# A change to a kernel

A Trainium2 kernel in Tile. Each change is traced through the code before it is run; then its result is given, and at the end why.

## The inputs

From the reference program:

~~~python
D_MODEL = 1024
BATCH = 1
SEQ = 512
DEPTH = 2
HEAD_DIM = 128
N_MEM_TOK = 256
MEM_HEADS = 4
MEM_W = MEM_HEADS * HEAD_DIM
A_GROUPS = ((128, 1), (512, 4), (2048, 16))
N_A_GROUPS = len(A_GROUPS)
A_HEADS = 8
A_W = A_HEADS * HEAD_DIM
B_Q_HEADS = 8
B_KV_HEADS = 2
B_GROUP = B_Q_HEADS // B_KV_HEADS
B_W = B_Q_HEADS * HEAD_DIM
B_KV_W = B_KV_HEADS * HEAD_DIM
MIX_W = A_W
BRANCH_W = MIX_W + MEM_W
IN_A = 3 * N_A_GROUPS * A_W + MEM_W + BRANCH_W
IN_B = B_W + 2 * B_KV_W + MEM_W + BRANCH_W
ROPE_THETA = 500000.0
ROT_DIM_A = HEAD_DIM // 4
AXIAL_THETA = 10000.0
GRID_W = 64
Q_BLOCK = 128
EPS = 1e-6
N_A = (DEPTH + 1) // 2
N_B = DEPTH // 2
kernel_name = 'hybrid_dilated_axial_gqa_encoder'
_drawn_inputs = setup_inputs
def setup_inputs(seed: int = 0) -> dict:
    key = jax.random.key(seed)
    ks = jax.random.split(key, 16)
    nrm = jax.random.normal
    f32 = jnp.float32
    return {
        'x': nrm(ks[0], (BATCH, SEQ, D_MODEL), f32),
        'mem': nrm(ks[1], (BATCH, N_MEM_TOK, D_MODEL), f32),
        'norm_g': 1.0 + 0.01 * nrm(ks[2], (DEPTH, D_MODEL), f32),
        'mem_norm_g': 1.0 + 0.01 * nrm(ks[3], (DEPTH, D_MODEL), f32),
        'w_mem_kv': nrm(ks[4], (DEPTH, D_MODEL, 2 * MEM_W), f32) * D_MODEL ** -0.5,
        'mem_qn_g': 1.0 + 0.01 * nrm(ks[5], (DEPTH, HEAD_DIM), f32),
        'mem_kn_g': 1.0 + 0.01 * nrm(ks[6], (DEPTH, HEAD_DIM), f32),
        'w_out': nrm(ks[7], (DEPTH, BRANCH_W, D_MODEL), f32) * BRANCH_W ** -0.5,
        'w_in_a': nrm(ks[8], (N_A, D_MODEL, IN_A), f32) * D_MODEL ** -0.5,
        'qn_a': 1.0 + 0.01 * nrm(ks[9], (N_A, N_A_GROUPS, HEAD_DIM), f32),
        'kn_a': 1.0 + 0.01 * nrm(ks[10], (N_A, N_A_GROUPS, HEAD_DIM), f32),
        'w_in_b': nrm(ks[11], (N_B, D_MODEL, IN_B), f32) * D_MODEL ** -0.5,
        'qn_b': 1.0 + 0.01 * nrm(ks[12], (N_B, HEAD_DIM), f32),
        'kn_b': 1.0 + 0.01 * nrm(ks[13], (N_B, HEAD_DIM), f32),
    }
def setup_inputs(seed=0):
    import zlib
    import numpy as np
    out = dict(_drawn_inputs(seed))
    spreads = {}
    factors = {'norm_g': 8.0,
     'mem_norm_g': 8.0,
     'mem_qn_g': 8.0,
     'mem_kn_g': 8.0,
     'qn_a': 8.0,
     'kn_a': 8.0,
     'qn_b': 8.0,
     'kn_b': 8.0}
    for name, (base, spread) in spreads.items():
        noise = np.random.default_rng([zlib.crc32(name.encode()), seed]).standard_normal(out[name].shape)
        drawn = base * np.exp(spread * noise) if base else spread * noise
        out[name] = __import__('jax').numpy.asarray(drawn.astype(out[name].dtype))
    for name, factor in factors.items():
        out[name] = (out[name] * factor).astype(out[name].dtype)
    return out
~~~

## The kernel

This version passes the check below. Parts that the changes do not touch are left out, as marked.

~~~python
import math
from contextlib import ExitStack
import numpy as np
import concourse.bass as bass
import concourse.tile as tile
from concourse import mybir
from concourse._compat import with_exitstack
F32 = mybir.dt.float32
F32R = mybir.dt.float32r
AF = mybir.ActivationFunctionType
ALU = mybir.AluOpType
AX = mybir.AxisListType
PSUM = bass.MemoryType.PSUM
DRAM = bass.MemoryType.DRAM
D, S, NM = 1024, 512, 256
EPS = 1e-6
QS = 128 ** -0.5
TCKW = {}
# ... lines 19 to 27 stand in the diff
KEEP = {"T2": 6, "T2b": 4, "O1": 4, "W1": 8, "W2": 9, "W2s": 8, "W1b": 5, "W2b": 8}
class Driver:
    def __init__(self):
        self.slot = 0
        self.urgent = []
        self.bulk = []
        self.after = []
        self.first = []
    def spawn(self, gen, delay=0):
        self.urgent.append([self.slot + delay, gen])
    def later(self, gen, delay=0):
        self.bulk.append([self.slot + delay, gen])
    def late(self, f):
        self.after.append(f)
    def soon(self, f):
        self.first.append(f)
    def _begin(self):
        first, self.first = self.first, []
        for f in first:
# ... lines 47 to 52 left out
    def tick(self, bulk=None):
# ... lines 54 to 58 left out
        n = bulk or BULK
        for t in self.bulk[:ACTIVE]:
# ... lines 61 to 65 left out
        self.after = []
# ... lines 67 to 73 left out
        self.after = []
    def drain(self):
        while self.urgent or self.bulk or self.first:
            self.tick(ACTIVE)
@with_exitstack
def trunk_kernel(ctx: ExitStack, tc: tile.TileContext, x, mem, wall, norm_g, mem_norm_g, gcol,
                 qn_a, kn_a, qn_b, kn_b, ident_d, mask_d, tab_a, tab_b, out):
    nc = tc.nc
    V, A, G, T = nc.vector, nc.scalar, nc.gpsimd, nc.tensor
    pool = ctx.enter_context(tc.tile_pool(name="pool", bufs=1))
    small = ctx.enter_context(tc.tile_pool(name="small", bufs=6))
    psum = ctx.enter_context(tc.tile_pool(name="psum", bufs=4, space=PSUM))
    dram = ctx.enter_context(tc.tile_pool(name="dram", bufs=4, space=DRAM))
    ctx.enter_context(tc.manual_schedule())
    drv = Driver()
    def big(dt=F32, name="big"):
        return pool.tile([128, 2048], dt, tag="big", name=name, bufs=NBIG)
    def m4(dt=F32, name="m4"):
        return pool.tile([128, 1024], dt, tag="m4", name=name, bufs=NM4)
    def s2(dt=F32, name="s2"):
        return pool.tile([128, 512], dt, tag="s2", name=name, bufs=NS2)
# ... lines 95 to 100 left out
    def split(hi, lo, src, act=True):
        if act:
            A.copy(hi, src)
        else:
            V.tensor_copy(hi, src)
        V.tensor_tensor(lo, src, hi.bitcast(F32), ALU.subtract)
# ... lines 107 to 113 left out
    class Weights:
        def __init__(self):
            self.items, self.last, self.need, self.allocs, self.sums = [], [], [], [], []
            d = g = 0
            for c, kind in enumerate(PLAN):
                base = len(self.items)
                if kind in GROUPS:
                    units, nb = GROUPS[kind]
                    for u in range(units):
                        for x in (2 * u, 2 * u + 1):
                            self.items.append((c, "P", x))
                            self.last.append(g + (u + 1) * nb - 1)
                            self.allocs.append(((c, "P", x), d, kind))
# ... lines 127 to 129 left out
                else:
                    n = 1 if kind in ("W1", "W1b") else 2
                    for i, k in enumerate(ORDER):
                        for x in range(n):
                            self.items.append((c, k, x))
                            self.last.append(g)
                            self.need.append(len(self.items))
                            g += 1
                    a = []
                    for k in ("21", "11", "12", "22"):
                        for x in range(n):
                            a.append(((c, k, x), d, kind))
# ... lines 142 to 148 left out
                    for k in ("T1", "T2", "T3", "T4"):
                        for x in range(n):
                            s, t, o = SUMS[k]
                            o = None if n == 1 and k == "T2" else o
                            self.sums.append(((c, k, x), (c, s, x), (c, t, x), o and (c, o, x)))
# ... lines 154 to 163 left out
            for _, s, t, o in self.sums:
# ... lines 165 to 167 left out
            for k, _, _, o in self.sums:
# ... lines 169 to 177 left out
        def alloc(self):
            key, d, kind = self.allocs.pop(0)
            self.live += 1
            self.tile[key] = m4(name="wl")
            self.at[key] = self.g
            return key, d
        def dma(self, most=9):
            while self.allocs and self.allocs[0][1] is not None and self.live < KEEP[self.allocs[0][2]] and most:
# ... lines 186 to 190 left out
        def sum(self, force=False, want=None):
            for n, (key, s, t, o) in enumerate(self.sums[:12]):
# ... lines 193 to 207 left out
                G.tensor_tensor(self.tile[key], self.tile[s], self.tile[t], ALU.subtract)
                self.use(s)
                self.use(t)
                self.sums.pop(n)
                return True
            return False
        def hi(self, force=False):
            i = self.n_hi
            if i >= len(self.items) or not self.ripe(self.items[i], force):
                return False
            if i >= RING and self.last[i - RING] > self.g:
                return False
            self.n_hi += 1
            wh = pool.tile([128, 1024], F32R, tag="wh", name="wh", bufs=RING)
            wo = pool.tile([128, 1024], F32R, tag="wo", name="wo", bufs=RING)
            A.copy(wh, self.tile[self.items[i]])
            self.hi_at.append(self.g)
            self.op.append((wh, wo))
            return True
        def lo(self):
            i = self.n_lo
            self.n_lo += 1
            wh, wo = self.op[i]
            (G if self.items[i][1] in LO_POOL.get(PLAN[self.items[i][0]], "") else V).tensor_tensor(wo, self.tile[self.items[i]], wh.bitcast(F32), ALU.subtract)
            self.lo_done.add(self.items[i])
            self.use(self.items[i])
        def ready(self, n):
            while self.n_lo < n:
                if self.n_hi == self.n_lo:
# ... lines 237 to 241 left out
                    assert self.hi(True), (self.g, key)
                self.lo()
        def advance(self):
            self.g += 1
            if self.n_lo < self.n_hi and self.hi_at[self.n_lo] < self.g:
                self.lo()
            self.sum()
            self.hi()
            self.dma()
            if self.g + 1 < len(self.need):
                self.ready(self.need[self.g + 1])
# ... lines 253 to 256 left out
    W = Weights()
    def chunk(units, nb, group, evac):
        ps = [None] * nb
        for u in range(units):
            w = []
            for h, l in (W.take(), W.take()):
                w += [(h[:, k * 512:(k + 1) * 512], l[:, k * 512:(k + 1) * 512]) for k in range(2)]
            for b in range(nb):
# ... lines 265 to 267 left out
                W.advance()
                if u == units - 1:
                    drv.spawn(evac(b, ps[b]), 2)
                drv.tick()
    n_half = [0]
    PRODUCTS = (("12", 0, True), ("11", 1, True), ("S1", 0, True), ("S2", 1, False), ("S4", 0, False), ("S3", 1, False), ("22", 0, True))
    def s_chunk(n, act, ev, tokens=True, pre=None, half=False):
        units, per = n // 256, 1024 // n
        bank, snap = [None, None], {}
        def keep(name, u, b):
            t = snap[name, u] = s2(name="sn")
            A.copy(t, b)
            yield 1
            if name == "s3":
                c = snap["s5", u]
                G.tensor_tensor(c, t, c, ALU.add)
                yield 2
                yield from ev("22", u, c)
        def add(q, name, u, b):
            t = snap[name, u]
            V.tensor_tensor(t, b, t, ALU.add)
            yield 1
            yield from ev(q, u, t)
        after = ((keep, "z"), (add, "11", "z"), (keep, "s5"), (keep, "s2"), (add, "12", "s2"), (keep, "s3"), (add, "21", "s3"))
        for i, (a, s, fresh) in enumerate(PRODUCTS):
            while a not in act:
                drv.tick()
            if fresh:
                bank[s] = [pj() for _ in range(units)]
            for x in range(units):
                wh, wo = [t.rearrange("p (k c) -> p k c", c=n) for t in W.take()]
                ah, al = act[a][:, 0], act[a][:, 1]
                for b in range(2):
                    if pre and i == x == 0 and b:
                        pre()
                    if half and b:
                        n_half[0] += 1
                        if n_half[0] % half == 0:
                            drv.half()
# ... lines 307 to 315 left out
                W.advance()
                if x == units - 1:
                    f, *arg = after[i]
                    for u in range(units):
                        d = 2 if f is keep else 2 + u + (units == 1 and i == 6)
                        drv.spawn(f(*arg, u, bank[s][u]), d)
                drv.tick()
    def rstd_of(ss, n):
        r = sm(n, "rstd")
        e = sm(n, "mse")
        G.tensor_scalar(e, ss, EPS, None, ALU.add)
        G.tensor_tensor(r, e, half[:, 0:n], ALU.pow)
# ... lines 328 to 338 left out
    A.activation(small.tile([128, 1], F32, tag="sm1", name="warm"), half[:, 0:1], AF.Exp)
    class Act:
        def __init__(self, n):
            per = 1024 // n
            self.tiles = [[m4(F32R, "act").rearrange("p (k t) -> p k t", k=per) for _ in range(8 // per)] for _ in range(2)]
            self.part = [[t[:, k] for t in ts for k in range(per)] for ts in self.tiles]
# ... lines 345 to 347 left out
    def norm_1(xb, both=False):
        ss = sm(2, "ss")
        for j in range(2):
            jk = s2(name="sq")
            if both and j:
                V.tensor_tensor_reduce(jk, xb[j], xb[j], 1.0 / 1024.0, 0.0, ALU.mult, ALU.add, ss[:, j:j + 1])
            else:
                A.activation(jk, xb[j], AF.Square, scale=1.0 / 32.0, accum_out=ss[:, j:j + 1])
        r, e = sm(1, "rstd"), sm(1, "mse")
        G.tensor_tensor(e, ss[:, 0:1], ss[:, 1:2], ALU.add)
        return rstd_of(e, 1)
    def norm_2(xb, r, row, js=(0, 1)):
        for j in js:
            V.scalar_tensor_tensor(xb[j], xb[j], r, row[j], ALU.mult, ALU.mult)
    def turn4(src, hi, lo, mid=None):
        p = at("xT")
        for k in range(4):
            T.transpose(p[:, k * 128:(k + 1) * 128], src[:, k * 128:(k + 1) * 128], ident)
        if mid:
            mid()
        split(hi, lo, p.rearrange("p (k t) -> p k t", k=4))
    def norm_3(xb, dst, c0, j):
        cs = slice(c0, c0 + 128)
        turn4(xb[j], dst.block(0, j, cs), dst.block(1, j, cs))
    def nat(b):
        return lambda act, p, k: act.part[p][k][:, b * 128:(b + 1) * 128]
    NAT = [nat(b) for b in range(4)]
    def proj_t(act, sels, evac):
        def group(w, u, b, p):
            for k in range(4):
                kk = 4 * u + k
                mm3(p, sels[b](act, 0, kk), sels[b](act, 1, kk), w[k][0], w[k][1], kk == 0, kk == 7)
        chunk(2, len(sels), group, evac)
    def put_h(H, k, c, src, *mid):
        if k not in H:
# ... lines 383 to 403 stand in the diff
            jk = small.tile([128, 128], F32, tag="junk", name="junk", bufs=2)
            A.activation(jk, p[:, j * 128:(j + 1) * 128], AF.Square, scale=QS, accum_out=ss[:, j:j + 1])
        return rstd_of(ss, n)
    def head_mul(p, r, n=4, dst=None):
        xn = (s2(name="xn") if dst is None else dst).rearrange("p (a b) -> p a b", a=4)
        V.tensor_tensor(xn[:, 0:n], p.rearrange("p (a b) -> p a b", a=4)[:, 0:n],
                        r[:, 0:n, None].to_broadcast([128, n, 128]), ALU.mult)
        return xn
    def transpose4(xn, n=4):
        p = at("qT")
        for j in range(n):
            T.transpose(p[:, j * 128:(j + 1) * 128], xn[:, j, :], ident)
        return p.rearrange("p (a b) -> p a b", a=4)
    gq_m = [gc[:, 6 + i:7 + i] for i in range(2)]
# ... lines 418 to 440 stand in the diff
        t = [m4(name="m") for _ in range(2)]
# ... lines 442 to 450 stand in the diff
        norm_2(t[0], n[0], rows["m"])
        yield 1
        norm_2(t[1], n[1], rows["m"])
        M = Act(NM)
        for b in range(2):
            for j in range(2):
                norm_3(t[b], M, b * 128, j)
            yield 1
        Ms[layer] = M
    def put_norm(q, gain, hi, lo):
        drv.late(lambda: A.activation(hi, q, AF.Copy, scale=gain))
        drv.soon(lambda: V.scalar_tensor_tensor(lo, q, gain, hi.bitcast(F32), ALU.mult, ALU.subtract))
        yield 1
    def mem_kv(layer, M):
        kt_ = [m4(F32R, "kmT").rearrange("p (h t) -> p h t", h=4) for _ in range(2)]
        vt_ = [m4(F32R, "vm").rearrange("p (b e) -> p b e", b=2) for _ in range(2)]
        def ev_k(b, p):
            r = head_sq(p)
            yield 1
            xn = head_mul(p, r)
            yield 1
            q = transpose4(xn)
            cs = slice(b * 128, (b + 1) * 128)
            yield from put_norm(q, gk_m[layer], kt_[0][:, :, cs], kt_[1][:, :, cs])
        def ev_v(b, p):
            A.copy(vt_[0][:, b], p)
            yield 1
            V.tensor_tensor(vt_[1][:, b], p, vt_[0][:, b].bitcast(F32), ALU.subtract)
# ... lines 479 to 485 stand in the diff
                yield 1
            for k, f, late in stages:
                if 0 <= t - k < n:
                    if late:
# ... lines 490 to 497 stand in the diff
            sp = sc[i] = at("sm").rearrange("p (b k) -> p b k", b=2)
            for j in range(2):
                cs = slice((2 * b2 + j) * 128, (2 * b2 + j + 1) * 128)
                mm3(sp[:, j, :], qm[h // 2][0][:, h % 2, cs], qm[h // 2][1][:, h % 2, cs], km[0][:, h, :], km[1][:, h, :], True, True)
        def top(i):
            pr[i] = (sm(2, "nmm"), sm(2, "denm"), s2(name="pm").rearrange("p (b k) -> p b k", b=2))
            V.tensor_reduce(pr[i][0], sc[i], axis=AX.X, op=ALU.max, negate=True)
        def exps(i):
            nm, den, pp = pr[i]
            sp = sc.pop(i)
            for j in range(2):
                A.activation(pp[:, j], sp[:, j], AF.Exp, bias=nm[:, j:j + 1], accum_out=den[:, j:j + 1])
        def scale(i):
            _, den, pp = pr[i]
            rd = sm(2, "rdm")
# ... lines 513 to 515 left out
        def turn(i):
            pp = pr.pop(i)[2]
            pt2 = m4(F32R, "pmT").rearrange("p (a k q) -> p a k q", a=2, k=2)
# ... lines 519 to 523 left out
        def hi(i):
            A.copy(pts[i][0], tp[i])
        def lo(i):
            V.tensor_tensor(pts[i][1], tp.pop(i), pts[i][0].bitcast(F32), ALU.subtract)
        def pv(i):
            h, b2 = divmod(i, 2)
            p = pts.pop(i)
            if b2 == 0:
                oo[h] = at("om")
            for k in range(2):
                hs = slice(h * 128, (h + 1) * 128)
                mm3(oo[h][:, b2 * 256:b2 * 256 + 256], vm[0][:, k, hs], vm[1][:, k, hs], p[0][:, k], p[1][:, k],
                    k == 0, k == 1)
        def out_(i):
            h, b2 = divmod(i, 2)
            if b2:
                os = put(h)
# ... lines 541 to 547 stand in the diff
                cs = slice(b * 128, (b + 1) * 128)
                while any(y is None for y in ys):
                    drv.tick()
                for k in range(4):
                    mm3(p, ys[k][0][:, cs], ys[k][1][:, cs], w[k][0], w[k][1], k == 0, k == 3)
            def ev(b, p, n=n):
                V.tensor_tensor(acc[b][n], p, acc[b][n], ALU.add)
                yield 1
                while (n, b) not in done:
# ... lines 557 to 563 stand in the diff
            if g < 2:
                yf[g] = [m4(name="yf") for _ in range(2)]
# ... lines 566 to 580 stand in the diff
                    return
                E.tensor_tensor(t, t, o, ALU.mult)
                yield 1
                tv = t.rearrange("p (h t) -> p h t", h=2)
                A.copy(yt[j][0][:, :, ts], tv)
                yield 1
                V.tensor_tensor(yt[j][1][:, :, ts], tv, yt[j][0][:, :, ts].bitcast(F32), ALU.subtract)
                y_done.add((g, i, j))
                if {(2, 0, j), (2, 1, j)} <= y_done:
                    for k in range(2):
                        ys[2 * j + k] = (yt[j][0][:, k], yt[j][1][:, k])
            s_chunk(256, H, ev, tokens=False, half=half)
        def prep_y():
            def wait(*gi):
                while not {(g, i, j) for g, i in gi for j in range(2)} <= y_done:
                    yield 1
            def put(k, src):
                t = big(F32R, "y" + k)
                for j in range(2):
                    js = slice(j * 512, (j + 1) * 512)
                    lo = t[:, 1024 + j * 512:1024 + (j + 1) * 512]
                    A.copy(t[:, js], src[j])
                    (G if k in Y_POOL else V).tensor_tensor(lo, src[j], t[:, js].bitcast(F32), ALU.subtract)
                YW[k] = t.rearrange("p (a k t) -> p a k t", a=2, k=4)
            while None in yf:
                yield 1
            a11, a21, a12, a22 = [[yf[g][j][:, i * 512:(i + 1) * 512] for j in range(2)] for g in range(2) for i in range(2)]
            yield from wait((1, 0))
            put("12", a12)
            yield 1
            yield from wait((0, 0))
            put("11", a11)
            yield 1
            yield from wait((0, 1), (1, 1))
            s1 = [s2(name="ys") for _ in range(2)]
            s2_ = [s2(name="ys") for _ in range(2)]
            for j in range(2):
                V.tensor_tensor(s1[j], a21[j], a22[j], ALU.add)
            for j in range(2):
                (V if Y2 == 0 else G).tensor_tensor(s2_[j], s1[j], a11[j], ALU.subtract)
            yield 1
            put("S1", s1)
            yield 1
            put("S2", s2_)
            for j in range(2):
                G.tensor_tensor(a12[j], a12[j], s2_[j], ALU.subtract)
            for j in range(2):
                G.tensor_tensor(a21[j], a11[j], a21[j], ALU.subtract)
            yield 1
            for k, src in (("S4", a12), ("S3", a21), ("22", a22)):
                put(k, src)
                yield 1
        return gate, prep_y, YW, ys
    def out_proj(YW, ys, src, evac, tiles, half=False):
        acc, done = {}, set()
        def load():
            for i in range(2):
                for u, t in enumerate(tiles()):
                    nc.sync.dma_start(t, src[2 * i + u])
                    acc[2 * i + u] = halves(t)
                yield 2
        def ev(q, u, t):
            b, n = 2 * (int(q[0]) - 1) + u, int(q[1]) - 1
            while b not in acc:
                yield 1
            V.tensor_tensor(acc[b][n], t, acc[b][n], ALU.add)
            done.add((n, b))
        drv.spawn(load(), ACC_AT)
        s_chunk(512, YW, ev, half=half)
        out_rest(ys, acc, done, evac)
    xv = x.rearrange("(p c) d -> c p d", c=4)
    xt = [m4(name="x") for _ in range(4)]
    rows = {}
    nc.scalar.dma_start(ident, ident_d)
    row0 = m4(name="row0")[0:1, :]
    nc.sync.dma_start(row0, norm_g[0:1, :])
    rows["x0"] = halves(row0)
    for c, n in enumerate(XW):
        nc.sync.dma_start(xt[c], xv[c])
        W.dma(n)
    tabA = s2(name="tabA")[:, 0:256].rearrange("p (b c d) -> p b c d", b=2, c=4)
    grA = s2(name="grA")[:, 0:192].rearrange("p (s c) -> p s c", s=6)
    nc.sync.dma_start(gc, gcol)
    nc.sync.dma_start(mask, mask_d)
    nc.sync.dma_start(tabA, tab_a.rearrange("p (b c d) -> p b c d", b=2, c=4))
    nc.sync.dma_start(grA[:, 0:3], qn_a[0:1, :, 0:32].to_broadcast([128, 3, 32]))
    nc.sync.dma_start(grA[:, 3:6], kn_a[0:1, :, 0:32].to_broadcast([128, 3, 32]))
    H, H2 = {}, {}
    xb = [halves(t) for t in xt]
    nst = {}
# ... lines 671 to 679 stand in the diff
        V.tensor_tensor(gk, gc[:, 0:3], gc[:, 3:6], ALU.mult)
        V.tensor_scalar(gk, gk, QS, None, ALU.mult)
        V.tensor_scalar(gc[:, 6:8], gc[:, 6:8], QS, None, ALU.mult)
        V.memset(gk[0:32, :], 1.0)
        V.tensor_scalar(grA[:, 0:3], grA[:, 0:3], QS, None, ALU.mult)
        yield 1
        for cs_ in range(2):
            G.tensor_tensor(ropeA[:, cs_], tabA[:, cs_, :, None, :].to_broadcast([128, 4, 6, 32]),
                            grA[:, None].to_broadcast([128, 4, 6, 32]), ALU.mult)
            yield 1
    first = row_bank("x0", WARM)
# ... lines 691 to 711 stand in the diff
    def ev_v0(q, u, t):
        i, j = int(q[0]) - 1, int(q[1]) - 1
        nc.sync.dma_start(v0w[2 * i + u][:, j * 512:(j + 1) * 512], t)
        yield 1
    drv.spawn(mem_norm(0), MEM_AT)
    s_chunk(512, H, ev_v0, pre=second)
    km, vm = mem_kv(0, Ms[0])
    od = dram.tile([12, 128, S], F32, name="od", bufs=1)
    o_done = set()
    def put_od(i, t=None):
        if t is None:
            return s2(name="o")
        nc.sync.dma_start(od[i], t)
        o_done.add(i)
    qm = [[m4(F32R, "qm").rearrange("p (h t) -> p h t", h=2) for _ in range(2)] for _ in range(2)]
    seen = [0]
    def ev_qm(q, u, t):
        i, j = int(q[0]) - 1, int(q[1]) - 1
        r = head_sq(t)
        yield 1
        head_mul(t, r, dst=t)
        yield 1
        p = at("qT")
        for n in range(4):
            T.transpose(p[:, n * 128:(n + 1) * 128], t[:, (n % 2 * 2 + n // 2) * 128:(n % 2 * 2 + n // 2 + 1) * 128], ident)
        p = p.rearrange("p (h t) -> p h t", h=2)
        hi, lo = [v[:, :, i * 256:(i + 1) * 256] for v in qm[j]]
        yield from put_norm(p, gq_m[0], hi, lo)
        seen[0] += 1
    s_chunk(256, H, ev_qm)
# ... lines 742 to 748 stand in the diff
        qs = m4(name="qs").rearrange("p (a t) -> p a t", a=2)
        ks = m4(name="ks").rearrange("p (a t) -> p a t", a=2)
        v12 = m4(name="v12").rearrange("p (b a e) -> p b a e", b=4, a=2)
        n_done = [0]
        def ev(q, u, t):
            i, j = int(q[0]) - 1, int(q[1]) - 1
            b = 2 * i + u
            n, s0 = (2, 4) if j else (4, 0)
            r = head_sq(t, n)
            if j:
                A.copy(v12[:, b], t[:, 256:512].rearrange("p (a e) -> p a e", a=2))
            yield Y[0]
            xn = head_mul(t, r, n, dst=t)
            ta = small.tile([128, 4, 32], F32, tag="ta", name="ta", bufs=2)
            tb_ = small.tile([128, 4, 32], F32, tag="tb", name="tb", bufs=2)
            G.tensor_tensor(ta[:, 0:n], xn[:, 0:n, 0:32], ropeA[:, 0, b, s0:s0 + n], ALU.mult)
            G.tensor_tensor(tb_[:, 0:n], xn[:, 0:n, 0:32], ropeA[:, 1, b, s0:s0 + n], ALU.mult)
            yield Y[1]
            V.tensor_tensor(xn[:, 0:n, 0:16], ta[:, 0:n, 0:16], tb_[:, 0:n, 16:32], ALU.subtract)
            V.tensor_tensor(xn[:, 0:n, 16:32], ta[:, 0:n, 16:32], tb_[:, 0:n, 0:16], ALU.add)
# ... lines 769 to 771 left out
            def put():
                if j:
                    A.activation(ks[:, 0, cs], p[:, 0], AF.Copy, scale=gk[:, 1:2])
                    V.tensor_scalar(ks[:, 1, cs], p[:, 1], gk[:, 2:3], None, ALU.mult)
                else:
                    A.copy(qs[:, :, cs], p[:, 1:3])
                    A.copy(qk0[:, 0].rearrange("p (a c) -> p c a", c=4)[:, b], p[:, 0])
                    V.tensor_scalar(qk0[:, 1].rearrange("p (a c) -> p c a", c=4)[:, b], p[:, 3], gk[:, 0:1], None, ALU.mult)
                n_done[0] += 1
            drv.late(put)
        s_chunk(512, H, ev)
        return qk0, qs, ks, v12, n_done
    MB = 3.0e38
    def attn_a(h, qk0, qs, ks, v12, n_done):
        while n_done[0] < 8:
            yield 1
        st = small.tile([128, 2, 2, 4], F32, tag="st", name="st", bufs=2)
        prob = [m4(name="p").rearrange("p (b k) -> p b k", b=4) for _ in range(2)]
        todo = []
        def exps():
            for o, b, c0, c1 in todo:
                A.activation(prob[o][:, b, c0:c1], prob[o][:, b, c0:c1], AF.Exp, bias=st[:, o, 0, b:b + 1],
                             scale=-1.0, accum_out=st[:, o, 1, b:b + 1])
            todo.clear()
        v0 = s2(name="v0").rearrange("p (b e) -> p b e", b=4)
# ... lines 797 to 800 left out
        G.memset(prob[0][:, 0, 0:64], 0.0)
        G.memset(prob[0][:, 3, 192:256], 0.0)
        for o in range(2):
            new = []
            for b2 in range(2):
                sp = at("sa").rearrange("p (b k) -> p b k", b=2)
                mine = []
                for i in range(2):
                    b = 2 * b2 + i
                    cs = slice(b * 128, (b + 1) * 128)
                    if o == 0:
                        lo, hi = max(0, 128 * b - 64), min(S, 128 * b + 192)
                        c0 = lo - (128 * b - 64)
                        c1 = c0 + hi - lo
                        T.matmul(sp[:, i, c0:c1], qk0[:, 0, cs], qk0[:, 1, lo:hi], start=True, stop=True, skip_group_check=True)
# ... lines 816 to 820 left out
                    mine.append((o, b, c0, c1))
                def top(mine=mine, sp=sp):
                    for i, (o, b, c0, c1) in enumerate(mine):
                        V.tensor_tensor_reduce(prob[o][:, b, c0:c1], sp[:, i, c0:c1], mask[:, o * 256 + c0:o * 256 + c1],
                                               -1.0, MB, ALU.add, ALU.min, st[:, o, 0, b:b + 1])
                drv.late(top)
# ... lines 827 to 854 left out
        A.activation(e, d, AF.Exp)
# ... lines 856 to 860 left out
        V.tensor_tensor(dn, w[:, 0], w[:, 1], ALU.add)
# ... lines 862 to 867 left out
        rs = put_od(h)
# ... lines 869 to 872 left out
        def turn(o):
            pts[o] = m4(name="pT").rearrange("p (k t) -> p k t", k=2)
            for k in range(2):
# ... lines 876 to 878 left out
                drv.late(lambda pt=pt, k=k: A.copy(pts[o][:, k], pt) if k == 0 else V.tensor_copy(pts[o][:, k], pt))
        def pv(o):
# ... lines 881 to 886 left out
            def comb():
                if o:
                    A.copy(rs, oo)
                else:
                    V.tensor_tensor(rs.rearrange("p (b a) -> p b a", b=4), oo.rearrange("p (a b) -> p b a", b=4),
                                    rs.rearrange("p (b a) -> p b a", b=4), ALU.add)
            drv.late(comb)
        scale(1)
        yield Y[6]
        scale(0)
        turn(1)
        yield Y[7]
        turn(0)
        yield Y[8]
        pv(1)
        yield Y[9]
# ... lines 903 to 909 stand in the diff
        else:
            if c == "b":
                drv.spawn(prep_y(), PREP_Y)
            gate(H, *{"m": (8, 0), "a": (0, 1), "b": (4, 2)}[c])
    x1d = dram.tile([4, 128, D], F32, name="x1d", bufs=1)
# ... lines 915 to 938 stand in the diff
    tb_raw = s2(name="tbraw").rearrange("p (c b e) -> p c b e", c=2, b=4)
    nc.sync.dma_start(tb_raw, tab_b.rearrange("p (c b e) -> p c b e", c=2, b=4))
    grB = s2(name="grB")[:, 0:256].rearrange("p (a e) -> p a e", a=2)
    nc.sync.dma_start(grB[:, 0], qn_b.to_broadcast([128, 128]))
    nc.sync.dma_start(grB[:, 1], kn_b.to_broadcast([128, 128]))
    def setup_b():
        V.tensor_scalar(grB[:, 0], grB[:, 0], QS, None, ALU.mult)
        for qk in range(2):
            for cs_ in range(2):
                G.tensor_tensor(ropeB[:, qk, cs_].rearrange("p b (h e) -> p b h e", h=2),
                                tb_raw[:, cs_, :, None, :].to_broadcast([128, 4, 2, 64]),
                                grB[:, qk].rearrange("p (h e) -> p h e", h=2)[:, None].to_broadcast([128, 4, 2, 64]), ALU.mult)
        yield 1
    drv.spawn(setup_b(), SET_B)
    od_b = dram.tile([12, 128, S], F32, name="odb", bufs=1)
    o_done_b = set()
    def put_ob(i, t=None):
        if t is None:
            return s2(name="o")
        nc.sync.dma_start(od_b[i], t)
        o_done_b.add(i)
# ... lines 960 to 964 left out
        return p.rearrange("p (h t) -> p h t", h=2)
    km, vm = mem_kv(1, Ms[1])
    qm_b = [[m4(F32R, "qm").rearrange("p (h t) -> p h t", h=2) for _ in range(2)] for _ in range(2)]
    seen_b = [0]
    def ev_qmb(q, u, t):
        i, j = int(q[0]) - 1, int(q[1]) - 1
        r = head_sq(t)
        yield 1
        head_mul(t, r, dst=t)
        yield 1
        p = turn_h(t)
        hi, lo = [v[:, :, i * 256:(i + 1) * 256] for v in qm_b[j]]
        yield from put_norm(p, gq_m[1], hi, lo)
        seen_b[0] += 1
    s_chunk(256, H2, ev_qmb)
# ... lines 980 to 986 stand in the diff
            return x.rearrange("p (b h e) -> p b h e", b=2, h=2)
# ... lines 988 to 1001 stand in the diff
        drv.late(lambda: A.copy(hi, p))
        drv.soon(lambda: V.tensor_tensor(lo, p, hi.bitcast(F32), ALU.subtract))
        yield 1
    kbT = [m4(F32R, "kbT").rearrange("p (h t) -> p h t", h=2) for _ in range(2)]
    vb = [m4(F32R, "vb").rearrange("p (b e) -> p b e", b=4) for _ in range(2)]
    n_rot = [0]
    def ev_kv(q, u, t):
        i, j = int(q[0]) - 1, int(q[1]) - 1
        if j:
            hi, lo = [v[:, 2 * i:2 * i + 2] for v in vb]
            tv = t.rearrange("p (b e) -> p b e", b=2)
            A.copy(hi, tv)
            yield 1
            V.tensor_tensor(lo, tv, hi.bitcast(F32), ALU.subtract)
        else:
            yield from ev_rot(t, 1, i, *[v[:, :, i * 256:(i + 1) * 256] for v in kbT])
        n_rot[0] += 1
    s_chunk(256, H2, ev_kv, half=HALF.get("kv"))
    qs_b = []
    def attn_b():
# ... lines 1022 to 1028 left out
        def top(i):
            pr[i] = sm(1, "nmb"), sm(1, "denb"), s2(name="pb")
            V.tensor_reduce(pr[i][0], sc[i], axis=AX.X, op=ALU.max, negate=True)
        def exps(i):
            nm, den, pp = pr[i]
            A.activation(pp, sc.pop(i), AF.Exp, bias=nm, accum_out=den)
        def scale(i):
            _, den, pp = pr[i]
            rd = sm(1, "rdb")
            V.reciprocal(rd, den)
            (G if SC_POOL else V).tensor_scalar(pp, pp, rd, 0.5, ALU.mult, ALU.mult)
        def turn(i):
            b2, j = divmod(i, 2)
            pp = pr.pop(i)[2]
            if j == 0:
                pts[b2] = [m4(F32R, "pbT").rearrange("p (k q) -> p k q", k=4) for _ in range(2)]
# ... lines 1045 to 1047 left out
        def hi(i):
            b2, j = divmod(i, 2)
            A.copy(pts[b2][0][:, :, j * 128:(j + 1) * 128], tp[i])
        def lo(i):
            b2, j = divmod(i, 2)
            qs = slice(j * 128, (j + 1) * 128)
            V.tensor_tensor(pts[b2][1][:, :, qs], tp.pop(i), pts[b2][0][:, :, qs].bitcast(F32), ALU.subtract)
# ... lines 1055 to 1062 left out
        def out_(i):
            h, b = divmod(i, 4)
            if b == 1:
                rs[h] = put_ob(h)
            if b % 2:
                A.copy(rs[h][:, (b - 1) * 128:(b + 1) * 128], oo.pop(i))
            if b == 3:
                put_ob(h, rs[h])
        yield from pipeline(32, (0, score, 0), (4, pv, 0), (3, turn, 0), (2, scale, 0), (1, exps, 0),
                            (0, top, 1), (3, hi, 1), (3, lo, 1), (4, out_, 1),
                            ready=lambda i: n_rot[0] >= 8 + i // 16 * 4)
    for kvh in range(2):
        qh, ql = [[m4(F32R, "qb").rearrange("p (h t) -> p h t", h=2) for _ in range(2)] for _ in range(2)]
        def ev_q(q, u, t, qh=qh, ql=ql):
            i, j = int(q[0]) - 1, int(q[1]) - 1
            yield from ev_rot(t, 0, i, *[v[j][:, :, i * 256:(i + 1) * 256] for v in (qh, ql)])
            n_rot[0] += 1
        qs_b.append((qh, ql))
# ... lines 1081 to 1087 stand in the diff
    gate(H2, 4, 2, HALF.get("b"))
    ov = out.rearrange("(p c) d -> c p d", c=4)
    def ev_o2(n, b, o):
        nc.scalar.dma_start(ov[b][:, n * 512:(n + 1) * 512], o[n])
        yield 1
    def acc_b():
        t = big(name="acc")
        return t[:, 0:1024], t[:, 1024:2048]
    out_proj(YW, ys, x1d, ev_o2, acc_b, HALF.get("o"))
    drv.drain()
def _pieces(w):
    k = w.shape[0]
    return w.reshape(k // 256, 2, 128, 512).transpose(0, 2, 1, 3).reshape(k // 256, 128, 1024)
def _quarters(w):
    n = w.shape[1] // 2
    return [w[r * 512:(r + 1) * 512, c * n:(c + 1) * n].reshape(n // 256, 1024 // n, 128, n).transpose(0, 2, 1, 3).reshape(-1, 128, 1024)
            for r, c in ((1, 0), (0, 0), (0, 1), (1, 1))]
def _weights(w_in_a, w_in_b, w_mem_kv, w_out):
    wa, wb = w_in_a[0], w_in_b[0]
    out = []
    def cols(w, *starts, n=512):
        out.append(_pieces(np.concatenate([w[:, s:s + n] for s in starts], axis=1)))
# ... lines 1110 to 1164 left out
def kernel(**inputs):
    import concourse.bacc as _bacc
    from concourse.bass_utils import run_bass_kernel_spmd as _run
    nc = _bacc.Bacc("TRN2", target_bir_lowering=False, num_devices=1, dynamic_dma_scratch_size=SCRATCH)
    arrays, args = {}, []
    for name, a in _arrays(inputs).items():
        a = np.ascontiguousarray(a)
        arrays[f"in_{name}_dram"] = a
        args.append(nc.dram_tensor(f"in_{name}_dram", a.shape, mybir.dt.from_np(a.dtype), kind="ExternalInput").ap())
    args.append(nc.dram_tensor("out_0_dram", (S, D), F32, kind="ExternalOutput").ap())
# ... lines 1175 to 1177 left out
    return r.results[0]["out_0_dram"].reshape(1, S, D)
~~~

## The check

Each version is built for the chip and then run in the instruction-level simulator with its race detector on. The run must end, and the outputs must be finite and agree with the reference within bounds. A version can fail by a data race, a semaphore race, a deadlock, NaN or inf, wrong values, a read of memory that it has not written, or a refusal by the build. The simulator fills memory that was never written with NaN and refuses most reads of bytes that still belong to an earlier tile. Tile gives a tile its slot at its first write; tiles of one tag take their slots in the order in which the code first writes them, while other ready work may be reordered; a deadlock over slots is found when the kernel is built. The race detector takes semaphore waits and drains, with what follows from them, as order. Queue order serves between TensorE's matmuls and transposes, except in the row-tile case below; on another engine it does not order a compute instruction's write after an earlier compute instruction's read, whatever the distance. It also counts as data races, when nothing orders them, two engines on one PSUM bank and 32-partition quadrant, reads included; two matmuls from different row tiles of one tiling mode into one bank and quadrant; and two Pool instructions in which different Q7 cores both read or both write the same 16 partitions, the cores being counted from each operand's start partition. A wait on an engine's compute instruction covers its earlier compute instructions. Most reads of SBUF or PSUM bytes last written under another tensor's name are refused, padding included.

## Change 1, to the kernel above

~~~diff
--- before.py
+++ after.py
@@ -19,9 +19,14 @@
 Y_POOL, Y2 = ("S4", "S3", "22"), 0
 NBIG, NM4, NS2, SCRATCH = 7, 23, 13, 2048
 RING, LEAD = 4, 2
-LO_POOL, XW, BOTH = {"W1b": ("22",)}, (1, 2, 0, 5), True
-BULK, ACTIVE, MEM_AT, SET_AT, WARM, MEM_B, PREP_Y, ACC_AT, PREP_B, HALF, SC_POOL, SET_B = 2, 2, 2, 15, 1, 12, 1, 4, 1, {"a": 3, "b": 3, "o": 3}, False, 11
-G_POOL = (False, True)
+LO_POOL, XW, BOTH = {"W1b": ("22",)}, (1, 2, 0, 5), False
+BULK, ACTIVE, MEM_AT, SET_AT, WARM, MEM_B, PREP_Y, ACC_AT, PREP_B, HALF, SC_POOL, SET_B = 2, 2, 3, 15, 1, 12, 1, 4, 1, {"a": 3, "b": 3, "o": 0}, False, 11
+MEM_STEP = 1, 1
+MEM_D = 4
+PD, W_EARLY = (1, 3, 1), True
+EO = 1, 2, 1, 1, 1
+YB = (1, 2, 1)
+G_POOL = ((), (0, 1))
 Y = [3, 2, 2, 2, 3, 2, 2, 1, 1, 1]
 A_ORDER = "01234567mab"
 PLAN = ["W2"] + ["T2"] * 2 + ["W1", "W2s"] + ["W2" if c.isdigit() else "W1" for c in A_ORDER[1:]] + ["W2"] + ["O1"] * 2 + ["T2b"] * 2 + ["W1b"] * 7 + ["W2b"] + ["O1"] * 2
@@ -383,21 +388,21 @@
             H[k] = big(F32R, "h" + k).rearrange("p (a k t) -> p a k t", a=2, k=4)
         cs = slice(c * 128, (c + 1) * 128)
         turn4(src, H[k][:, 0, :, cs], H[k][:, 1, :, cs], *mid)
-    def sums_h(H, top, low, c, sums):
+    def sums_h(H, top, low, c, sums, d=1):
         (a11, a12), (a21, a22) = top, low
         s1, s2_, s4 = s2(name="xs1"), s2(name="xs2"), s2(name="xs4")
         V.tensor_tensor(s1, a21, a22, ALU.add)
-        yield 1
+        yield d
         put_h(H, "S1", c, s1)
         V.tensor_tensor(s2_, s1, a11, ALU.subtract)
         G.tensor_tensor(a21, a11, a21, ALU.subtract)
         G.tensor_tensor(s4, a12, s2_, ALU.subtract)
         sums.append((s2_, s4, a21, a22))
-    def rest_h(H, sums):
+    def rest_h(H, sums, d=1):
         for i, k in enumerate(("S2", "S4", "S3", "22")):
             for c in range(2):
                 put_h(H, k, c, sums[c][i])
-            yield 1
+            yield d
     def head_sq(p, n=4):
         ss = sm(n, "hss")
         for j in range(n):
@@ -418,23 +423,16 @@
     gk_m = [gc[:, 8 + i:9 + i] for i in range(2)]
     def halves(t):
         return [t[:, 0:512], t[:, 512:1024]]
-    def row_load(name, src, t=None):
-        rows[name] = t or [s2(name="row") for _ in range(2)]
-        for j in (1, 0):
-            nc.scalar.dma_start(rows[name][j][0:1, :], src[:, j * 512:(j + 1) * 512])
+    def row_load(name, src):
+        t = m4(name="row")
+        nc.sync.dma_start(t, src.to_broadcast([128, D]))
+        rows[name] = halves(t)
     def row_bank(name, times=1):
         r = [at("row") for _ in range(2)]
         for j in (1, 0):
             for _ in range(times):
                 T.matmul(r[j], ones, rows[name][j][0:1, :], start=True, stop=True)
         return r
-    def row_keep(name, r):
-        t = halves(m4(name="row"))
-        for j in range(2):
-            A.copy(t[j], r[j])
-        rows[name] = t
-    def row_spread(name):
-        row_keep(name, row_bank(name))
     Ms = {}
     def mem_norm(layer):
         row_load("m", mem_norm_g[layer:layer + 1, :])
@@ -442,9 +440,7 @@
         for b in range(2):
             nc.sync.dma_start(t[b], mem[b * 128:(b + 1) * 128])
         t = [halves(v) for v in t]
-        yield 3
-        row_spread("m")
-        yield 1
+        yield MEM_D
         n = [norm_1(t[0])]
         yield 1
         n.append(norm_1(t[1]))
@@ -479,7 +475,7 @@
         proj_t(M, NAT[:2], ev_k)
         proj_t(M, NAT[:2], ev_v)
         return kt_, vt_
-    def pipeline(n, *stages, ready=None):
+    def pipeline(n, *stages, ready=None, step=1):
         last = max(k for k, _, _ in stages)
         for t in range(n + last):
             while ready and t < n and not ready(t):
@@ -490,8 +486,8 @@
                         drv.late(lambda f=f, i=t - k: f(i))
                     else:
                         f(t - k)
-            yield 1
-    def mem_attn(qm, km, vm, put):
+            yield step
+    def mem_attn(qm, km, vm, put, step):
         sc, pr, pts, tp, oo = {}, {}, {}, {}, {}
         def score(i):
             h, b2 = divmod(i, 2)
@@ -541,7 +537,7 @@
                 A.copy(os, oo.pop(h))
                 put(h, os)
         yield from pipeline(8, (0, score, 0), (4, pv, 0), (3, turn, 0), (2, scale, 0), (1, exps, 0),
-                            (0, top, 1), (3, hi, 1), (3, lo, 1), (4, out_, 1))
+                            (0, top, 1), (3, hi, 1), (3, lo, 1), (4, out_, 1), step=step)
     def out_rest(ys, acc, done, evac):
         for n in range(2):
             def group(w, u, b, p):
@@ -557,7 +553,7 @@
                     yield 1
                 yield from evac(n, b, acc[b])
             chunk(1, 4, group, ev)
-    def gates(od, o_done, E):
+    def gates(od, o_done, on_pool):
         ys, yf, y_done, YW = [None] * 4, [None, None], set(), {}
         def gate(H, first, g, half=False):
             yt = [[m4(F32R, "y").rearrange("p (h t) -> p h t", h=2) for _ in range(2)] for _ in range(2)] if g == 2 else None
@@ -566,15 +562,22 @@
             def ev(q, u, t):
                 i, j = int(q[0]) - 1, int(q[1]) - 1
                 h0, ts = first + 2 * j, slice(i * 256, (i + 1) * 256)
-                while not {h0, h0 + 1} <= o_done:
-                    yield 1
-                o = s2(name="og")
-                nc.sync.dma_start(o.rearrange("p (h t) -> p h t", h=2), od[h0:h0 + 2, :, ts].rearrange("h p t -> p h t"))
+                def load():
+                    o = s2(name="og")
+                    nc.sync.dma_start(o.rearrange("p (h t) -> p h t", h=2), od[h0:h0 + 2, :, ts].rearrange("h p t -> p h t"))
+                    return o
+                o = load() if {h0, h0 + 1} <= o_done else None
                 th = s2(name="th")
                 A.activation(th, t, AF.Tanh, scale=0.5)
                 yield 1
                 V.scalar_tensor_tensor(t, th, 1.0, t, ALU.add, ALU.mult)
                 yield 1
+                if not o:
+                    while not {h0, h0 + 1} <= o_done:
+                        yield 1
+                    o = load()
+                    yield 1
+                E = G if g in on_pool else V
                 if g < 2:
                     E.tensor_tensor(yf[g][j][:, i * 512:(i + 1) * 512], t, o, ALU.mult)
                     y_done.add((g, i, j))
@@ -671,9 +674,9 @@
     def prep():
         norm_2(xb[2], nst[2], first)
         sums = []
-        yield from sums_h(H, xb[0], xb[2], 0, sums)
+        yield from sums_h(H, xb[0], xb[2], 0, sums, PD[1])
         norm_2(xb[3], nst[3], first)
-        yield from sums_h(H, xb[1], xb[3], 1, sums)
+        yield from sums_h(H, xb[1], xb[3], 1, sums, PD[2])
         yield 1
         yield from rest_h(H, sums)
     def setup():
@@ -691,21 +694,26 @@
     nst[0] = norm_1(xb[0], True)
     W.hi(True)
     norm_2(xb[0], nst[0], first, (1,))
-    put_h(H, "12", 0, xb[0][1], W.lo)
-    nst[1] = norm_1(xb[1], BOTH)
+    def mid():
+        W.lo()
+        nst[1] = norm_1(xb[1], BOTH)
+    put_h(H, "12", 0, xb[0][1], mid)
+    if W_EARLY:
+        W.hi(True)
     norm_2(xb[1], nst[1], first, (1,))
     norm_2(xb[0], nst[0], first, (0,))
     norm_2(xb[1], nst[1], first, (0,))
     def second():
         put_h(H, "12", 1, xb[1][1])
-        W.hi(True)
+        if not W_EARLY:
+            W.hi(True)
         put_h(H, "11", 0, xb[0][0])
         nst[2] = norm_1(xb[2], BOTH)
         W.lo()
         put_h(H, "11", 1, xb[1][0])
         W.hi(True)
         nst[3] = norm_1(xb[3], BOTH)
-    drv.spawn(prep(), 1)
+    drv.spawn(prep(), PD[0])
     drv.spawn(setup(), SET_AT)
     v0d = dram.tile([S, D], F32, name="v0d", bufs=1)
     v0w = v0d.rearrange("(p c) d -> c p d", c=4)
@@ -742,7 +750,7 @@
     def mem_a():
         while seen[0] < 4:
             yield 1
-        yield from mem_attn(qm, km, vm, lambda h, t=None: put_od(8 + h, t))
+        yield from mem_attn(qm, km, vm, lambda h, t=None: put_od(8 + h, t), MEM_STEP[0])
     drv.later(mem_a())
     def head_chunk(h):
         qk0 = m4(name="qk0").rearrange("p (a t) -> p a t", a=2)
@@ -903,7 +911,7 @@
         pv(0)
         yield 2
         put_od(h, rs)
-    gate, prep_y, YW, ys = gates(od, o_done, G if G_POOL[0] else V)
+    gate, prep_y, YW, ys = gates(od, o_done, G_POOL[0])
     for c in A_ORDER:
         if c.isdigit():
             drv.later(attn_a(int(c), *head_chunk(int(c))))
@@ -915,24 +923,22 @@
     row_load("x1", norm_g[1:2, :])
     x1b, sums_b = {}, []
     def ev_o(n, b, x1):
-        if n == b == 0:
-            row_spread("x1")
         if n:
             for j in range(2):
                 nc.sync.dma_start(x1d[b][:, j * 512:(j + 1) * 512], x1[j])
             r = norm_1(x1)
-            yield 1
+            yield EO[0]
             norm_2(x1, r, rows["x1"])
             x1b[b] = x1
-            yield 1
+            yield EO[1]
             if b < 2:
                 put_h(H2, "12", b, x1[1])
                 put_h(H2, "11", b, x1[0])
             else:
-                yield from sums_h(H2, x1b[b - 2], x1, b - 2, sums_b)
+                yield from sums_h(H2, x1b[b - 2], x1, b - 2, sums_b, EO[2])
             if b == 3:
-                yield 1
-                yield from rest_h(H2, sums_b)
+                yield EO[3]
+                yield from rest_h(H2, sums_b, EO[4])
     drv.spawn(mem_norm(1), MEM_B)
     out_proj(YW, ys, xv, ev_o, lambda: [m4(name="acc") for _ in range(2)])
     ropeB = pool.tile([128, 2048], F32, tag="tabs", name="tabs", bufs=1).rearrange("p (a c b e) -> p a c b e", a=2, c=2, b=4)
@@ -980,7 +986,7 @@
     def mem_b():
         while seen_b[0] < 4:
             yield 1
-        yield from mem_attn(qm_b, km, vm, lambda h, t=None: put_ob(8 + h, t))
+        yield from mem_attn(qm_b, km, vm, lambda h, t=None: put_ob(8 + h, t), MEM_STEP[1])
     drv.later(mem_b())
     def rope_b(t, qk, i):
         def v(x):
@@ -988,14 +994,14 @@
         ta, sb = s2(name="ta"), s2(name="sb")
         V.tensor_tensor(v(ta), v(t), ropeB[:, qk, 0, 2 * i:2 * i + 2, None, :].to_broadcast([128, 2, 2, 128]), ALU.mult)
         G.tensor_tensor(v(sb), v(t), ropeB[:, qk, 1, 2 * i:2 * i + 2, None, :].to_broadcast([128, 2, 2, 128]), ALU.mult)
-        yield 1
+        yield YB[1]
         x, ta, sb = [y.rearrange("p (a e) -> p a e", a=4) for y in (t, ta, sb)]
         V.tensor_tensor(x[:, :, 0:64], ta[:, :, 0:64], sb[:, :, 64:128], ALU.subtract)
         V.tensor_tensor(x[:, :, 64:128], ta[:, :, 64:128], sb[:, :, 0:64], ALU.add)
-        yield 1
+        yield YB[2]
     def ev_rot(t, qk, i, hi, lo):
         r = head_sq(t)
-        yield 1
+        yield YB[0]
         head_mul(t, r, dst=t)
         yield from rope_b(t, qk, i)
         p = turn_h(t)
@@ -1081,7 +1087,7 @@
         s_chunk(256, H2, ev_q, half=HALF.get(kvh))
         if kvh == 0:
             drv.later(attn_b())
-    gate, prep_y, YW, ys = gates(od_b, o_done_b, G if G_POOL[1] else V)
+    gate, prep_y, YW, ys = gates(od_b, o_done_b, G_POOL[1])
     gate(H2, 8, 0, HALF.get("m"))
     gate(H2, 0, 1, HALF.get("a"))
     drv.spawn(prep_y(), PREP_B)
~~~

### Trace

1. Hunks in order.
   - Constants: `BOTH` False, `MEM_AT` 3, `HALF["o"]` 0; new `MEM_STEP`, `MEM_D`, `PD = (1, 3, 1)`, `W_EARLY`, `EO`, `YB`; `G_POOL` becomes tuples.
   - `sums_h`, `rest_h`: yield lengths `d`.
   - `row_load`: one broadcast DMA into an m4 tile; `row_keep` and `row_spread` go, with their matmuls and two PSUM "row" banks.
   - `mem_norm`: one wait, `MEM_D`.
   - `pipeline`, `mem_attn`: `step`.
   - `gates`: the engine is chosen by g; the `og` load is early or late.
   - `prep`: `PD[1]`, `PD[2]` go to `sums_h`.
   - Start-up: `norm_1(xb[1])` moves into `mid`; `W.hi(True)` moves before the chunk.
   - `ev_o`, `rope_b`, `ev_rot`: named delays.

2. Row load. `nc.sync.dma_start(t, src.to_broadcast([128, D]))` has a [1,1024] DRAM source and a [128,1024] fp32 destination, 4 KiB per partition. Repeating a source is legal for DMA. All 128 partitions are written before `norm_2(..., rows["m"])` reads them. `rows["x1"]` is loaded before `out_proj` and read in `ev_o` at n = 1. Are there leftover users of `row_spread`? The `mem_norm` and `ev_o` calls are both deleted in the diff. `row_bank("x0", WARM)` stays, and `rows["x0"]` is still set from `row0`.

3. m4 slots. The old code took the m4 tile of the "m" row a few ticks later and that of the "x1" row only in `ev_o`, and held each to the same last reader. The new one takes each earlier and drops two s2 tiles for each. The exact peak against `NM4` = 23 cannot be formed with the weight-allocation lines left out. The growth is each row tile's earlier start.

4. Gates. `E = G if g in on_pool else V` is set before every use of `E`. Operands `t`, `o`, `yf` are SBUF (`t` is an `s2` snapshot), so Pool is legal. In `ev`, if `o_done` lacks the heads, the load follows the wait loop, after `put_od` has issued the DRAM writes, so the read comes later in the code than the write. `th` is already consumed by then, so fewer s2 tiles are held while waiting. `if not o` tests a tile view against None; the printed lines show nothing that makes a tile view false.

5. Start-up weights. Before: hi, lo (as `mid`), then hi, lo, hi inside `second`. Now: hi, lo in `mid`, hi before the chunk, then lo, hi in `second`. At each lo, `n_hi` exceeds `n_lo` by one: 1/0, then 2/1. All `W.dma(n)` calls precede, and g is the same in both orders, so `ripe` sees the same state. `nst[1]` is set in `mid`, run by `turn4` inside `put_h`, before `norm_2(xb[1], nst[1], first, (1,))`. That closes it.

6. `prep` against the first chunk. `s_chunk(512, H, ev_v0, pre=second)` has units = 2, so each product runs x = 0, 1 with one `drv.tick()` per x. Products are "12", "11", "S1". Four ticks therefore precede the test `while a not in act` for "S1". What does that test prove? `put_h` creates `H["S1"]` on its first call (`if k not in H`), that is for c = 0 only. The tile is `[p, 2, 4, 256]`, and c = 0 fills columns 0:128 of each plane while c = 1 fills 128:256.

7. When is each half written? The old values: slot 1 runs the first part for c = 0; slot 2 does `put_h(H, "S1", 0, ...)` and starts c = 1; slot 3 does `put_h(H, "S1", 1, ...)`. Both halves are in place within four ticks, whether the slot counter moves at a tick's start or its end. The new values: slot 1 starts c = 0, `yield d` with d = 3 moves to slot 4, where `put_h(H, "S1", 0, ...)`, `norm_2(xb[3])` and the start of the second `sums_h` run. Then d = 1 moves to slot 5 for `put_h(H, "S1", 1, ...)`.

8. Run the product loop with it.
   - Counter moving at the tick's start: tick 4 is slot 4 and writes c = 0. "S1" is then in `act`, and x = 0 issues matmuls at once; tick 5, which writes c = 1, follows them.
   - Counter moving at the end: after tick 4 the key is absent, the `while` runs tick 5 (slot 4), the key appears and the loop ends. x = 0 issues its matmuls, and tick 6 writes c = 1.
   
   Under both, c = 1 comes one tick after x = 0.

9. Does x = 0 read c = 1? The matmul lines 307 to 315 are left out. The printed lines bound them: `pre` is called at i = 0, x = 0, b = 1, and it is `second` that writes `put_h(H, "12", 1, ...)`. So b = 0 reads only c = 0. The weights taken for x = 0 belong to that x, and both units' banks are finished at x = 1, so the c = 1 part of x = 0's contraction must be done at b = 1. Nothing ticks between b = 0 and b = 1, since `half` is False here. So b = 1 of i = 2, x = 0 reads `H["S1"][:, 0, 0:2, 128:256]` and the same part of its lo plane before any write to them.

10. What lies there? "12", "11" and "S1" are the first three tiles of tag "big", which has `NBIG` = 7 slots, so unless an unseen tile used that slot these bytes were never written. Tile orders by what the code writes first: the later `split` into c = 1 becomes a write after that read, and cannot supply it. Semaphores do not repair it.

11. Remaining places. `rest_h` writes both c of a key without a yield between, so the guard holds for S2, S4, S3 and "22". For H2, `EO[2]` = 1 keeps the old spacing. `MEM_STEP` is 1 twice, the same as before. `YB[1]` = 2 only lengthens tile lives. `HALF["o"]` = 0 is false in `if half and b`. The PSUM "row" pair from `first` now lives to slot 4, while `put_h` uses other banks briefly; no fault shows there.

12. Weighing: the one fault found is the missing second half of "S1" in the first chunk, on every schedule, since emission order fixes it. The forecast is a read of memory not yet written, whose NaN would otherwise spread into v of layer 0. The doubt left is the unseen matmul lines and tick body.

Verdict before the run: it reads memory that it has not written, or goes out of bounds (chance of passing: 12 in 100).

### Result

The version read memory that it had not written, or went out of bounds.

~~~text
RuntimeError: Attempt to read data for sbuf tensor hS1_295 (id: 76) accessed memory that's uninitialized
~~~

## Trying a fix

Steps 6 to 9 found this fault: `hS1_295` is the tile of `H["S1"]`, and the message's uninitialized read is the half that c = 1 fills. `PD[1]` = 3 moved that write past the first "S1" matmuls. The repair makes `s_chunk` wait for both halves.

~~~diff
--- before.py
+++ after.py
@@ -296,5 +296,5 @@
         after = ((keep, "z"), (add, "11", "z"), (keep, "s5"), (keep, "s2"), (add, "12", "s2"), (keep, "s3"), (add, "21", "s3"))
         for i, (a, s, fresh) in enumerate(PRODUCTS):
-            while a not in act:
+            while a not in act or (i or not pre) and act.get((a, "half")):
                 drv.tick()
             if fresh:
@@ -389,4 +389,5 @@
         cs = slice(c * 128, (c + 1) * 128)
         turn4(src, H[k][:, 0, :, cs], H[k][:, 1, :, cs], *mid)
+        H[k, "half"] = c == 0
     def sums_h(H, top, low, c, sums, d=1):
         (a11, a12), (a21, a22) = top, low
~~~

Each key filled by `put_h` now stays marked as half until c = 1 is emitted, so the "S1" matmuls follow both writes. The first product with `pre` is exempt, because `second` writes its c = 1 itself; `YW` has no marks. The loop adds a tick or so at start-up before the "S1" banks are taken. The remaining risk is another fault behind this one, such as slots in m4 or s2 after the changed delays, or a race in unseen lines. Chance of passing: 76 in 100.

The patched version passed the check.

The run confirms that waiting for both halves of "S1" ends the uninitialized read and that nothing behind it fails the check; the patched version was not run on a chip. The patch cures the fault and keeps `PD` = (1, 3, 1). It gives up only chunk work ahead of c = 1, by one extra tick before "S1" under both counts of step 8. The guard also covers the `H2` keys, which no run tested alone. That b = 1 reads c = 1 rests on left-out matmul lines.

## Why change 1 failed

A read gets only what the code has written before it: Tile orders accesses by where they stand in the code, so a write traced after a read is made to wait for it and cannot supply it. Before the change the guard was just as incomplete; one yield of 1 per half protected these lines, since it put both halves in place by slot 3. A chip would also multiply bytes not holding this half, so the sums are harmed (not run).

The trace in hindsight. Steps 6 to 9 decided it, and they hold.

False: step 11, "`YB[1]` = 2 only lengthens tile lives". `rope_b` waits `YB[1]` between the products and the subtraction, so it also moves the later steps of `ev_rot`. Also false: step 4, "fewer s2 tiles are held while waiting". The old `ev` waited before it took either `og` or `th`, so it held only `t` then, as the new one does. Step 11 is also incomplete on `H2`: `EO[2]` = 1 keeps that one wait, but `EO[1]` = 2 moves each `put_h` into `H2` a slot later after its `norm_2`, so those readers needed a recount too.

Step 9 rested on left-out matmul lines 307 to 315, inferring from `pre` that b = 1 reads c = 1; the message agrees, since "S1" was read uninitialized. Step 8 covered both readings of the left-out tick body; neither run tells them apart, since the version with change 1 reads too early under both and the patched version waits long enough under both. Step 3 left the m4 peak open; the build came through, as the simulator ran. Step 10's free slot is settled by "uninitialized".

To carry over. When a delay changes in a generator that fills a shared tile in parts, recount the ticks to its reader and check whether the reader's guard tests the last part or only that the tile exists.
